# A change to a kernel

A Trainium2 kernel in Tile. Each change is traced through the code before it is run; then its result is given, and at the end why.

## The inputs

From the reference program:

~~~python
D_MODEL = 1024
BATCH = 1
SEQ = 1024
DEPTH = 1
CHUNK = 64
Q_BLOCK = 128
CONV_WIDTH = D_MODEL // 2
CONV_K = 3
DA_HEADS = 4
DA_HEAD_DIM = 64
DA_V_DIM = 2 * DA_HEAD_DIM
DA_QK_WIDTH = 2 * DA_HEADS * DA_HEAD_DIM
DA_V_WIDTH = DA_HEADS * DA_V_DIM
D_FF = 2816
ROPE_THETA = 10000.0
NORM_EPS = 1e-6
LAMBDA_STD = 0.1
IN_SPLITS = [CONV_WIDTH, CONV_WIDTH, CONV_WIDTH, DA_QK_WIDTH, DA_QK_WIDTH, DA_V_WIDTH, D_MODEL, D_MODEL]
IN_WIDTH = sum(IN_SPLITS)
kernel_name = "hybrid_conv_diffattn_macaron_block"
_drawn_inputs = setup_inputs
def setup_inputs(seed: int = 0) -> dict:
    key = jax.random.key(seed)
    ks = jax.random.split(key, 24)
    f32 = jnp.float32
    def w(k, shape, fan_in):
        return jax.random.normal(k, shape, f32) * (fan_in ** -0.5)
    def gain(k, shape):
        return 1.0 + 0.02 * jax.random.normal(k, shape, f32)
    L = DEPTH
    return {
        "x": jax.random.normal(ks[0], (BATCH, SEQ, D_MODEL), f32),
        "norm_ffn1": gain(ks[1], (L, D_MODEL)),
        "ffn1_gate": w(ks[2], (L, D_MODEL, D_FF), D_MODEL),
        "ffn1_up": w(ks[3], (L, D_MODEL, D_FF), D_MODEL),
        "ffn1_down": w(ks[4], (L, D_FF, D_MODEL), D_FF),
        "norm_mix": gain(ks[5], (L, D_MODEL)),
        "w_in": w(ks[6], (L, D_MODEL, IN_WIDTH), D_MODEL),
        "b_gate": 0.01 * jax.random.normal(ks[7], (L, 2 * D_MODEL), f32),
        "conv_w": w(ks[8], (L, CONV_K, CONV_WIDTH), CONV_K),
        "w_conv_out": w(ks[9], (L, CONV_WIDTH, D_MODEL), CONV_WIDTH),
        "lambda_q1": LAMBDA_STD * jax.random.normal(ks[10], (L, DA_HEAD_DIM), f32),
        "lambda_k1": LAMBDA_STD * jax.random.normal(ks[11], (L, DA_HEAD_DIM), f32),
        "lambda_q2": LAMBDA_STD * jax.random.normal(ks[12], (L, DA_HEAD_DIM), f32),
        "lambda_k2": LAMBDA_STD * jax.random.normal(ks[13], (L, DA_HEAD_DIM), f32),
        "subln_g": gain(ks[14], (L, DA_V_DIM)),
        "w_attn_out": w(ks[15], (L, DA_V_WIDTH, D_MODEL), DA_V_WIDTH),
        "w_o": w(ks[16], (L, D_MODEL, D_MODEL), D_MODEL),
        "norm_ffn2": gain(ks[17], (L, D_MODEL)),
        "ffn2_gate": w(ks[18], (L, D_MODEL, D_FF), D_MODEL),
        "ffn2_up": w(ks[19], (L, D_MODEL, D_FF), D_MODEL),
        "ffn2_down": w(ks[20], (L, D_FF, D_MODEL), D_FF),
        "norm_final": gain(ks[21], (D_MODEL,)),
    }
def setup_inputs(seed=0):
    import zlib
    import numpy as np
    out = dict(_drawn_inputs(seed))
    spreads = {}
    factors = {'norm_ffn1': 4.77,
     'b_gate': 26.346,
     'lambda_q1': 200.0,
     'subln_g': 41.768,
     'norm_ffn2': 21.657,
     'norm_final': 20.915,
     'lambda_q2': 43.28,
     'lambda_k2': 8.0}
    for name, (base, spread) in spreads.items():
        noise = np.random.default_rng([zlib.crc32(name.encode()), seed]).standard_normal(out[name].shape)
        drawn = base * np.exp(spread * noise) if base else spread * noise
        out[name] = __import__('jax').numpy.asarray(drawn.astype(out[name].dtype))
    for name, factor in factors.items():
        out[name] = (out[name] * factor).astype(out[name].dtype)
    return out
~~~

## The kernel

This version passes the check below.

~~~python
import math
from collections import deque
from contextlib import ExitStack
import numpy as np
import concourse.bass as bass
import concourse.tile as tile
from concourse import mybir
from concourse._compat import with_exitstack
from concourse.masks import make_identity
F32 = mybir.dt.float32
F32R = mybir.dt.float32r
AF = mybir.ActivationFunctionType
ALU = mybir.AluOpType
AX = mybir.AxisListType
P = 128
SEQ = 1024
TH = 512
D = 1024
DFF = 2816
NFP = DFF // 256
NWP = 20
EPS = 1e-6
HEADS = 4
LAM_INIT = 0.8 - 0.6 * math.exp(-0.3 * 0)
NEG_BIG = -1.5e38
C_G1, C_GM, C_G2, C_GF = 0, 8, 16, 24
C_BG = 32
C_CW = 48
C_SUB = 60
C_LAM = 61
C_N = 61 + 256
SCHEME = {
    1: (((0, 0, 1), (1, 1, 1)), ((0, 0, 1), (1, 1, 1)), ((0, 0, 1), (1, 1, 1))),
    2: (((1, 0, 1), (1, 1, 1)), ((0, 0, 1),), ((1, 0, 1), (1, 1, -1))),
    3: (((0, 0, 1),), ((0, 1, 1), (1, 1, -1)), ((0, 1, 1), (1, 1, 1))),
    4: (((1, 1, 1),), ((1, 0, 1), (0, 0, -1)), ((0, 0, 1), (1, 0, 1))),
    5: (((0, 0, 1), (0, 1, 1)), ((1, 1, 1),), ((0, 0, -1), (0, 1, 1))),
    6: (((1, 0, 1), (0, 0, -1)), ((0, 0, 1), (0, 1, 1)), ((1, 1, 1),)),
    7: (((0, 1, 1), (1, 1, -1)), ((1, 0, 1), (1, 1, 1)), ((0, 0, 1),)),
}
ORDER_PAIR = (2, 4, 5, 3, 1, 7, 6)
ORDER_RES = (5, 3, 1, 7, 4, 2, 6)
class Blocks:
    def __init__(self, k, nk):
        self.k, self.nk = k, nk
        self.q = [[None, None], [None, None]]
        self.made = {}
        self.left = {}
    def tiles(self, i):
        k = self.k
        if i not in self.made:
            self.made[i] = (k.t("Q", [P, self.nk, TH], F32R), k.t("Q", [P, self.nk, TH], F32R))
        hi, lo = self.made[i]
        def one(c):
            k.combo(SCHEME[i][1], lambda kk, t: self.q[kk][t][:, c, :], hi[:, c], lo[:, c], k.b_hi_act, k.b_lo_pool, "b")
        return [lambda c=c: one(c) for c in range(self.nk)]
    def plan(self, i):
        if i in self.left or i in self.made:
            return
        self.left[i] = deque()
        def first():
            self.left[i].extend(self.tiles(i))
        self.left[i].append(None)
        def step():
            l = self.left[i]
            if not l:
                return
            if l[0] is None:
                l.popleft()
                first()
            l.popleft()()
        for _ in range(self.nk):
            self.k.bg.append(step)
        self.step = step
    def get(self, i):
        if i not in self.left and i not in self.made:
            self.plan(i)
        l = self.left[i]
        if l and l[0] is None:
            l.popleft()
            l.extend(self.tiles(i))
        while l:
            l.popleft()()
        return self.made[i]
class K:
    BUFS = {"Q": 18, "A": 4, "F": 4, "C": 9, "Sa": 2, "Sb": 2}
    AHEAD = 4
    BG = 4
    add_pool = 0.7
    lo_pool = 0.25
    b_lo_pool = 0.25
    b_hi_act = 0.7
    def __init__(self, ctx, tc, io):
        self.tc = tc
        self.nc = tc.nc
        self.io = io
        self.n = 0
        ep = lambda **kw: ctx.enter_context(tc.tile_pool(**kw))
        self.sb = ep(name="sb", bufs=1)
        self.psum = ep(name="psum", bufs=1, space=bass.MemoryType.PSUM)
        self.dram = ep(name="dram", bufs=1, space=bass.MemoryType.DRAM)
        self.acc = {}
        self.queue = deque()
        self.bg = deque()
        self.rot = self.na = 0
        self.half = None
    def t(self, tag, shape, dtype=F32, bufs=None):
        self.n += 1
        return self.sb.tile(shape, dtype, tag=tag, name=f"{tag}_{self.n}", bufs=bufs or self.BUFS.get(tag, 1))
    def C(self, dtype=F32):
        return self.t("C", [P, TH], dtype)
    PS_BUFS = {"ps": 2, "sc": 2, "ot": 1, "at": 1}
    def ps(self, tag="ps"):
        self.n += 1
        w = SEQ if tag == "sc" else TH
        return self.psum.tile([P, w], F32, tag=tag, name=f"{tag}_{self.n}", bufs=self.PS_BUFS[tag])
    def psd(self):
        kind = ("ps", "sc", "half", "at", "ot", "sc", "half", "ps")[self.rot % 8]
        self.rot += 1
        if kind == "half":
            return self.half
        r = self.ps(kind)
        if kind == "sc":
            self.half = r[:, TH:]
            return r[:, :TH]
        return r
    def dt(self, name, shape):
        return self.dram.tile(shape, F32, tag=name, name=name)
    def submit(self, prep, run):
        self.queue.append((run, prep()))
        if len(self.queue) > self.AHEAD:
            self.step()
    def step(self):
        run, a = self.queue.popleft()
        run(a)
    def flush(self):
        while self.queue:
            self.step()
        self.rot, self.half = 0, None
    def background(self, n=None):
        for _ in range(min(len(self.bg), n or self.BG)):
            self.bg.popleft()()
    def share(self, key, frac):
        a = self.acc.get(key, 0.0) + frac
        hit = a >= 1.0 - 1e-9
        self.acc[key] = a - 1.0 if hit else a
        return hit
    def tt(self, out, a, b, op, pool=0.0, key="tt"):
        e = self.nc.gpsimd if self.share(key, pool) else self.nc.vector
        e.tensor_tensor(out, a, b, op)
    def split(self, src, hi, lo, hi_act=1.0, lo_pool=0.0, key="s"):
        if self.share(key + "h", hi_act):
            self.nc.scalar.copy(hi, src)
        else:
            self.nc.vector.tensor_copy(hi, src)
        self.tt(lo, src, hi.bitcast(F32), ALU.subtract, lo_pool, key + "l")
    def combo(self, terms, get, hi, lo, hi_act, lo_pool, key):
        a = get(terms[0][0], terms[0][1])
        if len(terms) == 2:
            b = get(terms[1][0], terms[1][1])
            s = self.t("S" + key, [P, TH])
            n = 1
            for d in a.shape[1:]:
                n *= d
            s = s[:, :n]
            if len(a.shape) == 3:
                s = s.rearrange("p (a b) -> p a b", b=a.shape[2])
            self.tt(s, a, b, ALU.add if terms[1][2] > 0 else ALU.subtract, self.add_pool, "add")
            a = s
        self.split(a, hi, lo, hi_act, lo_pool, key)
    def make_a(self, i, get, nk):
        self.na += 1
        o = self.t("AF"[self.na % 2], [P, 2, nk, P], F32R)
        self.combo(SCHEME[i][0], get, o[:, 0], o[:, 1], 1.0, self.lo_pool, "a")
        return o
    def mm3(self, ps, a, b, nk):
        hi, lo = b
        mm = self.nc.tensor.matmul
        for k in range(nk):
            mm(ps, a[:, 0, k], hi[:, k], start=k == 0, stop=False)
            mm(ps, a[:, 0, k], lo[:, k], start=False, stop=False)
            mm(ps, a[:, 1, k], hi[:, k], start=False, stop=k == nk - 1)
    def load_raw(self, src):
        r = self.t("Q", [P, 2, 8, P])
        self.nc.sync.dma_start(r, src)
        return r
    def pair_jobs(self, raw, B, done, order=ORDER_PAIR):
        nc = self.nc
        left, C = {}, {}
        for i in order:
            for (o, t, s) in SCHEME[i][2]:
                left[o, t] = left.get((o, t), 0) + 1
        def job(n, i):
            def prep():
                return self.make_a(i, lambda o, k: raw[:, o, 4 * k : 4 * k + 4, :], 4)
            def run(a):
                b = B.get(i)
                ps = self.psd()
                self.mm3(ps, a, b, 4)
                if n + 1 < len(order):
                    B.plan(order[n + 1])
                self.background()
                for (o, t, s) in SCHEME[i][2]:
                    if (o, t) not in C:
                        C[o, t] = self.C()
                        if s > 0:
                            nc.scalar.copy(C[o, t], ps)
                        else:
                            nc.scalar.mul(C[o, t], ps, -1.0)
                    else:
                        nc.vector.tensor_tensor(C[o, t], C[o, t], ps, ALU.add if s > 0 else ALU.subtract)
                    left[o, t] -= 1
                    if left[o, t] == 0:
                        done(o, t, C[o, t])
            return prep, run
        return [job(n, i) for n, i in enumerate(order)]
    def two(self, a, b, first):
        if first:
            return [a[0], b[0], a[1], b[1]] + a[2:] + b[2:]
        return [x for ab in zip(a, b) for x in ab]
    def res_chunk(self, B, Wq, h, nk, scale, done=None, pre=None):
        nc = self.nc
        last = {}
        for i in ORDER_RES:
            for (o, t, s) in SCHEME[i][2]:
                last[o, t] = i
        def job(n, i, j):
            def prep():
                if n == 0 and j == 0:
                    B.get(i)
                if j == 0 and n + 1 < 7:
                    B.plan(ORDER_RES[n + 1])
                return self.make_a(i, lambda o, k: Wq[o][k][:, :nk, j * P : (j + 1) * P], nk)
            def run(a):
                b = B.get(i)
                ps = self.psd()
                self.mm3(ps, a, b, nk)
                self.background(2 if done is None else None)
                for (o, t, s) in SCHEME[i][2]:
                    hs = h[o][t][:, j, :]
                    nc.vector.scalar_tensor_tensor(hs, ps, scale * s, hs, ALU.mult, ALU.add)
                    if done is not None and last[o, t] == i:
                        done(o, t, j)
            return prep, run
        for n, i in enumerate(ORDER_RES):
            if n == 4 and pre is not None:
                pre()
            for j in range(4):
                self.submit(*job(n, i, j))
    def rstd(self, ps, n, width, light=False):
        nc = self.nc
        y = self.C()[:, :width]
        v = self.C()[:, :width]
        nc.scalar.activation(y, ps, AF.Abs_reciprocal_sqrt, bias=self.eps, scale=1.0 / n)
        nc.vector.tensor_scalar(v, ps, 0.5 / n, 0.5 * EPS, ALU.mult, ALU.add)
        a = self.C()[:, :width]
        if light:
            nc.scalar.activation(a, y, AF.Square)
            nc.gpsimd.tensor_tensor(v, a, v, ALU.mult)
        else:
            nc.vector.tensor_tensor(a, y, y, ALU.mult)
            nc.vector.tensor_tensor(v, a, v, ALU.mult)
        nc.vector.scalar_tensor_tensor(a, v, -1.5, y, ALU.add, ALU.mult)
        return a
    def setup(self):
        nc = self.nc
        self.cst = self.t("cst", [P, C_N])
        nc.sync.dma_start(self.cst, self.io["consts"])
        self.ones = self.t("ones", [P, P])
        nc.vector.memset(self.ones, 1.0)
        self.eps = self.t("eps", [P, 1])
        nc.vector.memset(self.eps, EPS)
        self.ng = self.t("ng", [P, 32])
        nc.vector.tensor_scalar(self.ng, self.cst[:, 0:32], -1.0, None, ALU.mult)
    def ffn_loads(self, wg, wu):
        return [self.load_raw(wg[0]), self.load_raw(wu[0])]
    def ffn_in(self, raws, B, wg, wu, gd):
        nc = self.nc
        for j in range(NFP):
            rg, ru = raws
            G = {}
            def gate_done(o, t, c, G=G):
                G[o, t] = c
                nc.scalar.activation(c, c, AF.Silu)
            def up_done(o, t, c, G=G, j=j):
                g = G[o, t]
                self.tt(g, g, c, ALU.mult, 0.75, "gu")
                nc.sync.dma_start(gd[o][t][:, j, :], g)
            jobs = self.two(self.pair_jobs(rg, B, gate_done), self.pair_jobs(ru, B, up_done),
                            False)
            for n, (p, r) in enumerate(jobs):
                if n == 2 and j + 1 < NFP:
                    raws = [self.load_raw(wg[j + 1]), self.load_raw(wu[j + 1])]
                self.submit(p, r)
    CH = ((0, 4), (4, 8), (8, 11))
    def ffn_out(self, hsrc, gd, wd, done, pre=None):
        nc = self.nc
        h = [[None, None], [None, None]]
        for c, (j0, j1) in enumerate(self.CH):
            nk = j1 - j0
            B = Blocks(self, nk)
            Wq = [[None, None], [None, None]]
            for i in ORDER_RES:
                for (k, t, s) in SCHEME[i][1]:
                    if B.q[k][t] is None:
                        B.q[k][t] = self.t("Q", [P, nk, TH])
                        nc.sync.dma_start(B.q[k][t], gd[k][t][:, j0:j1, :])
                for (o, k, s) in SCHEME[i][0]:
                    if Wq[o][k] is None:
                        Wq[o][k] = self.t("Q", [P, nk, TH])
                        nc.sync.dma_start(Wq[o][k], wd[k, o, :, j0:j1, :])
                for (o, t, s) in SCHEME[i][2]:
                    if h[o][t] is None:
                        h[o][t] = self.t("Q", [P, 4, TH])
                        nc.sync.dma_start(h[o][t], hsrc[o][t])
            if c == len(self.CH) - 1:
                done.h = h
                self.res_chunk(B, Wq, h, nk, 0.5, done, pre)
            else:
                self.res_chunk(B, Wq, h, nk, 0.5)
    def load_h(self, src):
        h = [[None, None], [None, None]]
        for t in range(2):
            for o in range(2):
                h[o][t] = self.t("Q", [P, 4, TH])
                self.nc.sync.dma_start(h[o][t], src[o][t])
        return h
class Finish:
    def __init__(self, k, gcol, spill):
        self.k, self.gcol, self.spill = k, gcol, spill
        self.h = None
        self.st, self.cnt = {}, {0: 0, 1: 0}
        self.B = Blocks(k, 4)
    def __call__(self, o, t, j):
        k, nc = self.k, self.k.nc
        src = self.h[o][t][:, j, :]
        sq = k.C()
        nc.scalar.activation(sq, src, AF.Square)
        if t not in self.st:
            self.st[t] = sq
        else:
            k.tt(self.st[t], self.st[t], sq, ALU.add)
        if self.B.q[o][t] is None:
            self.B.q[o][t] = k.t("Q", [P, 4, TH])
        c = self.gcol + 4 * o + j
        nc.scalar.activation(self.B.q[o][t][:, j, :], src, AF.Copy, scale=k.ng[:, c : c + 1])
        if self.spill is not None and j == 3:
            nc.sync.dma_start(self.spill[o][t], self.h[o][t])
        self.cnt[t] += 1
        if self.cnt[t] == 8:
            k.bg.append(lambda: self.scale(t))
            for a in range(2):
                for b in range(4):
                    k.bg.append(lambda a=a, b=b: self.apply(t, a, b))
            self.after(t)
    def scale(self, t):
        k = self.k
        ps = k.psd()
        k.nc.tensor.matmul(ps, k.ones, self.st[t], start=True, stop=True)
        self.r = k.rstd(ps, D, TH)
    def apply(self, t, a, b):
        u = self.B.q[a][t][:, b, :]
        self.k.tt(u, u, self.r, ALU.mult, 0.35, "u")
    def after(self, t):
        for i in (2, 4) if t == 0 else (5,):
            self.B.plan(i)
class FinishMix(Finish):
    def __init__(self, k, gcol, spill):
        super().__init__(k, gcol, spill)
        self.ud = {x: k.dt(f"ud{x[0]}{x[1]}", [P, 4, TH]) for x in ((0, 1), (1, 0))}
    def apply(self, t, a, b):
        super().apply(t, a, b)
        if a != t:
            self.k.nc.sync.dma_start(self.ud[a, t][:, b, :], self.B.q[a][t][:, b, :])
class FinishOut(Finish):
    def apply(self, t, a, b):
        super().apply(t, a, b)
        self.k.nc.sync.dma_start(self.k.io["out"][a, t, :, b, :], self.B.q[a][t][:, b, :])
    def after(self, t):
        pass
class Mixer:
    def __init__(self, k):
        self.k = k
        d = k.dt
        self.qk = {(w, p): d(f"qk{w}{p}", [4, 64, SEQ]) for w in "qk" for p in range(2)}
        self.vd = [d(f"vd{h}", [P, SEQ]) for h in range(HEADS)]
        self.yd = [[d(f"yd{a}{t}", [P, 2, TH]) for t in range(2)] for a in range(2)]
        self.od = [[d(f"od{a}{t}", [P, 2, TH]) for t in range(2)] for a in range(2)]
        self.gd = [[d(f"gd{w}{j}", [P, 4, TH]) for j in range(4)] for w in range(2)]
        self.zd = [d(f"zd{j}", [P, SEQ]) for j in range(4)]
    def constants(self):
        k, nc = self.k, self.k.nc
        self.ident = k.t("ident", [P, P])
        make_identity(nc, self.ident)
        mm = k.C()
        nc.gpsimd.memset(mm[:, 0:192], 0.0)
        nc.gpsimd.memset(mm[0:1, 0:64], 1.0)
        nc.gpsimd.memset(mm[0:1, 128:192], NEG_BIG)
        self.mask = k.t("msk", [P, 192], F32R)
        nc.vector.tensor_copy(self.mask, mm[:, 0:192])
        lam = k.C()
        lv = k.cst[:, C_LAM : C_LAM + 256]
        nc.vector.tensor_tensor(lam[:, 0:64], lv[:, 0:64], lv[:, 64:128], ALU.mult)
        nc.vector.tensor_tensor(lam[:, 64:128], lv[:, 128:192], lv[:, 192:256], ALU.mult)
        ls = k.t("lams", [P, 4])
        nc.vector.tensor_reduce(ls[:, 0:2], lam[:, 0:128].rearrange("p (a b) -> p a b", b=64), AX.X, ALU.add)
        nc.scalar.activation(ls[:, 2:4], ls[:, 0:2], AF.Exp)
        self.nlam = k.t("nlam", [P, 1])
        nc.vector.tensor_tensor(self.nlam, ls[:, 3:4], ls[:, 2:3], ALU.subtract)
        nc.vector.tensor_scalar(self.nlam, self.nlam, LAM_INIT, None, ALU.subtract)
        self.gsub = k.t("gsub", [P, 1])
        nc.vector.tensor_scalar(self.gsub, k.cst[:, C_SUB : C_SUB + 1], -(1.0 - LAM_INIT), None, ALU.mult)
    def rope_done(self, which, p):
        k, nc = self.k, self.k.nc
        X = {}
        def done(o, t, c):
            X[o, t] = c
            if (1 - o, t) not in X:
                return
            x1, x2 = X[0, t], X[1, t]
            cos, sin = self.cs[:, 0, t * TH : (t + 1) * TH], self.cs[:, 1, t * TH : (t + 1) * TH]
            b, d = k.C(), k.C()
            tt = lambda *a: k.tt(*a, 0.5, "rope")
            tt(b, x2, sin, ALU.mult)
            tt(d, x1, sin, ALU.mult)
            tt(x1, x1, cos, ALU.mult)
            tt(x2, x2, cos, ALU.mult)
            tt(x1, x1, b, ALU.subtract)
            tt(x2, x2, d, ALU.add)
            dst = self.qk[which, p]
            for hh, x in ((0, x1), (1, x2)):
                for c4 in range(4):
                    nc.sync.dma_start(dst[c4, 32 * hh : 32 * hh + 32, t * TH : (t + 1) * TH], x[32 * c4 : 32 * c4 + 32, :])
        return done
    def v_done(self, p):
        def done(o, t, c):
            self.k.nc.sync.dma_start(self.vd[2 * p + o][:, t * TH : (t + 1) * TH], c)
        return done
    def conv_done(self, j):
        k, nc = self.k, self.k.nc
        X, Z = {}, {}
        def done(o, t, c):
            X[o, t] = c
            if (1 - o, t) not in X:
                return
            z = Z[t] = k.t("C", [P, TH + 2])
            k.tt(z[:, 2:], X[1, t], X[0, t], ALU.mult, 1.0, "z")
            if len(Z) < 2:
                return
            nc.gpsimd.memset(Z[0][:, 0:2], 0.0)
            nc.vector.tensor_copy(Z[1][:, 0:2], Z[0][:, TH:])
            w = lambda a: k.cst[:, C_CW + 3 * j + a : C_CW + 3 * j + a + 1]
            for th in range(2):
                zc, z = X[0, th], Z[th]
                nc.scalar.mul(zc, z[:, 2:], w(2))
                nc.vector.scalar_tensor_tensor(zc, z[:, 1 : TH + 1], w(1), zc, ALU.mult, ALU.add)
                nc.vector.scalar_tensor_tensor(zc, z[:, 0:TH], w(0), zc, ALU.mult, ALU.add)
                nc.sync.dma_start(self.zd[j][:, th * TH : (th + 1) * TH], zc)
        return done
    def bg_done(self, jp):
        k, nc = self.k, self.k.nc
        def done(o, t, c):
            zc = k.C()
            nc.sync.dma_start(zc, self.zd[2 * jp + o][:, t * TH : (t + 1) * TH])
            k.tt(c, c, zc, ALU.mult, 1.0, "bg")
            nc.sync.dma_start(self.yd[jp][t][:, o, :], c)
        return done
    def gate_bias(self, w, j, o):
        c = C_BG + 8 * w + j + 4 * o
        return self.k.cst[:, c : c + 1]
    def gate_done(self, w, j):
        k, nc = self.k, self.k.nc
        def done(o, t, c):
            if w == 0:
                nc.scalar.activation(c, c, AF.Sigmoid, bias=self.gate_bias(w, j, o))
            nc.sync.dma_start(self.gd[w][j][:, 2 * o + t, :], c)
        return done
    PAIRS = ([("k", 0), ("q", 0), ("v", 0), ("k", 1), ("q", 1), ("v", 1)]
             + [("c", 0), ("c", 1), ("b", 0), ("c", 2), ("c", 3), ("b", 1)]
             + [("g", 0, j) for j in range(4)] + [("g", 1, j) for j in range(4)])
    def loads(self):
        k = self.k
        r = [k.load_raw(k.io["w_in"][0]), k.load_raw(k.io["w_in"][1])]
        self.cs = k.t("Q", [P, 2, SEQ])
        k.nc.sync.dma_start(self.cs, k.io["rope"])
        return r
    def jobs(self, idx, raw, B):
        pr = self.PAIRS[idx]
        done = {"k": lambda: self.rope_done("k", pr[1]), "q": lambda: self.rope_done("q", pr[1]),
                "v": lambda: self.v_done(pr[1]), "c": lambda: self.conv_done(pr[1]),
                "b": lambda: self.bg_done(pr[1]), "g": lambda: self.gate_done(pr[1], pr[2])}[pr[0]]()
        return self.k.pair_jobs(raw, B, done)
    def head(self, h):
        k, nc = self.k, self.k.nc
        p, c0 = h // 2, 2 * (h % 2)
        kst = k.t("Q", [P, 2, SEQ], F32R)
        v = k.t("Q", [P, 2, 8, P], F32R)
        self.kv[h] = (kst, v)
        for s in range(2):
            kds = []
            for a in range(2):
                kd = k.C()
                for r in range(2):
                    nc.sync.dma_start(kd[64 * r : 64 * r + 64, :], self.qk["k", p][c0 + s][:, a * TH : (a + 1) * TH])
                kds.append(kd)
            yield
            for a, kd in enumerate(kds):
                ks = kst[:, s, a * TH : (a + 1) * TH]
                nc.scalar.copy(ks, kd)
                nc.gpsimd.tensor_tensor(ks[64:128], kd[64:128], ks[64:128].bitcast(F32), ALU.subtract)
                yield
        vraws = []
        for a in range(2):
            vraws.append(k.C())
            nc.sync.dma_start(vraws[a], self.vd[h][:, a * TH : (a + 1) * TH])
        yield
        for a, vraw in enumerate(vraws):
            tp = k.ps("at")
            for b in range(4):
                nc.tensor.transpose(tp[:, b * P : (b + 1) * P], vraw[:, b * P : (b + 1) * P], self.ident)
            src = tp.rearrange("p (b n) -> p b n", n=P)
            k.split(src, v[:, 0, 4 * a : 4 * a + 4], v[:, 1, 4 * a : 4 * a + 4], 1.0, 0.0, "v")
            yield
    def load_q(self, h, qp):
        k, nc = self.k, self.k.nc
        p, c0 = h // 2, 2 * (h % 2)
        qraw = k.t("C", [P, 2, 256])
        for r in range(2):
            nc.sync.dma_start(qraw[64 * r : 64 * r + 64], self.qk["q", p][c0 : c0 + 2, :, qp * 256 : (qp + 1) * 256].rearrange("s f n -> f s n"))
        qs = self.qs[h, qp] = k.t("A", [P, 2, 2, 256], F32R)
        yield
        nc.scalar.copy(qs[:, 0], qraw)
        nc.gpsimd.tensor_tensor(qs[:, 1], qraw, qs[:, 0].bitcast(F32), ALU.subtract)
    def score(self, h, qp, qb, s):
        k, nc = self.k, self.k.nc
        qs, kst = self.qs[h, qp], self.kv[h][0]
        n = (2 * qp + qb + 1) * P
        sc = k.ps("sc")
        for a in range(0, n, TH):
            w = min(TH, n - a)
            for hl in range(2):
                nc.tensor.matmul(sc[:, a : a + w], qs[:, hl, s, qb * P : (qb + 1) * P], kst[:, s, a : a + w],
                                 start=hl == 0, stop=hl == 1 and a + w < n)
        nc.tensor.matmul(sc[:, n - 64 : n], self.mask[:, 0:128], self.mask[:, 128:192], start=False, stop=True)
        self.sc[h, qp, qb, s] = sc[:, :n]
    def peak(self, h, qp, qb, s):
        k, nc = self.k, self.k.nc
        sc = self.sc[h, qp, qb, s]
        if s == 0:
            self.e[h, qp, qb] = k.t("Q", [P, 2, SEQ]), k.t("sm", [P, 8], bufs=4)
        sm = self.e[h, qp, qb][1]
        nc.vector.tensor_reduce(sm[:, s : s + 1], sc, AX.X, ALU.max)
    def expo(self, h, qp, qb, s):
        k, nc = self.k, self.k.nc
        sc = self.sc.pop((h, qp, qb, s))
        e, sm = self.e[h, qp, qb]
        nc.scalar.mul(sm[:, 2 + s : 3 + s], sm[:, s : s + 1], -0.125)
        nc.scalar.activation(e[:, s, : sc.shape[1]], sc, AF.Exp, bias=sm[:, 2 + s : 3 + s], scale=0.125, accum_out=sm[:, 4 + s : 5 + s])
    def combine(self, h, qp, qb):
        k, nc = self.k, self.k.nc
        e, sm = self.e[h, qp, qb]
        n = (2 * qp + qb + 1) * P
        nc.vector.reciprocal(sm[:, 6:8], sm[:, 4:6])
        nc.vector.tensor_tensor(sm[:, 7:8], sm[:, 7:8], self.nlam, ALU.mult)
        nc.gpsimd.tensor_scalar(e[:, 0, :n], e[:, 0, :n], sm[:, 6:7], 1.0, ALU.mult, ALU.mult)
        nc.vector.scalar_tensor_tensor(e[:, 0, :n], e[:, 1, :n], sm[:, 7:8], e[:, 0, :n], ALU.mult, ALU.add)
    def turn(self, h, qp, i):
        k, nc = self.k, self.k.nc
        if i > qp:
            return
        tp = k.ps("at").rearrange("p (b q n) -> p b q n", b=2, q=2)
        for b in range(2):
            for qb in range(2):
                if not (i == qp and b == 1 and qb == 0):
                    e = self.e[h, qp, qb][0]
                    nc.tensor.transpose(tp[:, b, qb], e[:, 0, (2 * i + b) * P : (2 * i + b + 1) * P], self.ident)
        self.tp[h, qp, i] = tp
    def turned(self, h, qp, i):
        k = self.k
        if i > qp:
            return
        tp = self.tp.pop((h, qp, i))
        at = self.at[h, qp, i] = k.t("A", [P, 2, 2, 2, P], F32R)
        if i == qp:
            for b in range(2):
                k.split(tp[:, b, b:], at[:, 0, b, b:], at[:, 1, b, b:], 1.0, 0.0, "at")
            for qb in range(2):
                self.e.pop((h, qp, qb))
        else:
            k.split(tp, at[:, 0], at[:, 1], 1.0, 0.0, "at")
    def av(self, h, qp, i):
        k, nc = self.k, self.k.nc
        if i > qp:
            return
        at = self.at.pop((h, qp, i))
        v = self.kv[h][1]
        if i == 0:
            self.ot[h, qp] = k.ps("ot")[:, :256]
        ot = self.ot[h, qp]
        for b in range(2):
            f = 1 if i == qp and b == 1 else 0
            for m, (x, y) in enumerate(((0, 0), (0, 1), (1, 0))):
                nc.tensor.matmul(ot[:, f * P :], v[:, x, 2 * i + b], at[:, y, b, f:].rearrange("p q n -> p (q n)"),
                                 start=i == 0 and b == 0 and m == 0, stop=i == qp and b == 1 and m == 2)
    def result(self, h, qp):
        k, nc = self.k, self.k.nc
        osb = k.C()[:, :256]
        nc.scalar.activation(osb, self.ot.pop((h, qp)), AF.Copy)
        q0 = (qp % 2) * 256
        nc.sync.dma_start(self.od[h // 2][qp // 2][:, h % 2, q0 : q0 + 256], osb)
    def attend(self, fill, late):
        self.tp, self.at, self.ot = {}, {}, {}
        units = [(h, qp) for h in range(HEADS) for qp in (range(4) if h % 2 == 0 else range(3, -1, -1))]
        for _ in self.head(0):
            pass
        for _ in self.load_q(*units[0]):
            pass
        empty = iter(())
        nxt = empty
        last = None
        for n in range(len(units) + 2):
            u = units[n] if n < len(units) else None
            p = units[n - 1] if 0 < n <= len(units) else None
            on = lambda f, x, *a: f(*x, *a) if x is not None else None
            ql = self.load_q(*units[n + 1]) if n + 1 < len(units) else empty
            if n % 4 == 1 and n // 4 + 1 < HEADS:
                nxt = self.head(n // 4 + 1)
            next(nxt, None)
            if n >= 13:
                next(late, None)
            next(ql, None)
            on(self.score, u, 0, 0)
            fill()
            on(self.peak, u, 0, 0)
            on(self.expo, u, 0, 0)
            on(self.score, u, 0, 1)
            if last is not None:
                self.av(*last, last[1])
                self.result(*last)
            on(self.peak, u, 0, 1)
            on(self.turn, p, 0)
            on(self.turned, p, 0)
            on(self.expo, u, 0, 1)
            fill()
            next(nxt, None)
            if n >= 13:
                next(late, None)
            on(self.score, u, 1, 0)
            on(self.turn, p, 1)
            on(self.peak, u, 1, 0)
            on(self.turned, p, 1)
            on(self.expo, u, 1, 0)
            if p is not None and p[1] > 0:
                self.av(*p, 0)
            fill()
            next(ql, None)
            on(self.score, u, 1, 1)
            on(self.turn, p, 2)
            on(self.peak, u, 1, 1)
            on(self.turned, p, 2)
            on(self.combine, u, 0)
            on(self.expo, u, 1, 1)
            if p is not None and p[1] > 1:
                self.av(*p, 1)
            fill()
            on(self.turn, p, 3)
            on(self.turned, p, 3)
            if p is not None and p[1] > 2:
                self.av(*p, 2)
            on(self.combine, u, 1)
            next(nxt, None)
            if n >= 13:
                next(late, None)
            last = p
    def plain(self, idxs, f):
        k, nc = self.k, self.k.nc
        H = {(0, 0): f.B.get(2), (1, 1): f.B.get(5)}
        for x in ((1, 0), (0, 1)):
            u = k.t("Q", [P, 4, TH])
            nc.sync.dma_start(u, f.ud[x])
            hi, lo = k.t("Q", [P, 4, TH], F32R), k.t("Q", [P, 4, TH], F32R)
            for c in range(4):
                k.split(u[:, c], hi[:, c], lo[:, c], 0.7, 0.5, "pl")
            H[x] = hi, lo
        todo = [(i, o) for i in idxs for o in range(2)]
        raw = {}
        def weights(i, o):
            if i not in raw:
                raw[i] = k.load_raw(k.io["w_in"][i])
            r = []
            for kk in range(2):
                a = k.t("F", [P, 2, 4, P], F32R)
                k.split(raw[i][:, o, 4 * kk : 4 * kk + 4, :], a[:, 0], a[:, 1], 1.0, 0.5, "pw")
                r.append(a)
            return r
        ws = weights(*todo[0])
        yield
        late = None
        for n, (i, o) in enumerate(todo):
            a = ws
            _, w, j = self.PAIRS[i]
            for t in range(2):
                ps = k.ps()
                c = 0
                for kk in range(2) if t == 0 else (1, 0):
                    hi, lo = H[kk, t]
                    for q in range(4):
                        for x, y in ((0, hi), (0, lo), (1, hi)):
                            nc.tensor.matmul(ps, a[kk][:, x, q], y[:, q], start=c == 0, stop=c == 23)
                            c += 1
                        if q == 1 and late is not None:
                            late()
                            late = None
                        if q % 2:
                            yield
                def late(ps=ps, o=o, t=t, w=w, j=j):
                    g = k.C()
                    nc.scalar.copy(g, ps)
                    nc.sync.dma_start(self.gd[w][j][:, 2 * o + t, :], g)
                if t == 0 and n + 1 < len(todo):
                    ws = weights(*todo[n + 1])
                if t == 1 and o == 0 and i + 1 in idxs:
                    raw[i + 1] = k.load_raw(k.io["w_in"][i + 1])
        late()
    def split_y(self, src):
        k = self.k
        r = k.t("Q", [P, 2, 2, TH], F32R)
        for j in range(2):
            k.split(src[:, j], r[:, 0, j], r[:, 1, j], 0.7, 0.4, "y")
        return r
    def merge(self, w, yq, wsrc, m):
        k, nc = self.k, self.k.nc
        def weights(j, o):
            raw = k.t("C", [P, 4, P])
            nc.sync.dma_start(raw, wsrc[j][:, o])
            a = k.t("F", [P, 2, 4, P], F32R)
            k.split(raw, a[:, 0], a[:, 1], 1.0, 0.5, "ma")
            return a
        def gates(j, o, t):
            g = k.C()
            nc.sync.dma_start(g, self.gd[w][j][:, 2 * o + t, :])
            if w == 1:
                nc.scalar.activation(g, g, AF.Sigmoid, bias=self.gate_bias(w, j, o))
            return g
        todo = [(j, o) for j in range(4) for o in range(2)]
        G = 2
        ws = {x: weights(*x) for x in todo[:G]}
        for n in range(0, len(todo), G):
            for t in range(2):
                for i, (j, o) in enumerate(todo[n : n + G]):
                    g = gates(j, o, t)
                    a = ws[j, o] if t == 0 else ws.pop((j, o))
                    ps = k.ps()
                    c = 0
                    for kk in range(4):
                        if c == 6:
                            yield
                        b = yq[kk // 2][t]
                        for x, y in ((0, 0), (0, 1), (1, 0)):
                            nc.tensor.matmul(ps, a[:, x, kk], b[:, y, kk % 2], start=c == 0, stop=c == 11)
                            c += 1
                    if t == 1 and n + G < len(todo):
                        ws[todo[n + G + i]] = weights(*todo[n + G + i])
                    ms = m[o][t][:, j]
                    if w == 0:
                        nc.scalar.copy(ms, ps)
                        nc.gpsimd.tensor_tensor(ms, ms, g, ALU.mult)
                    else:
                        nc.vector.tensor_tensor(g, ps, g, ALU.mult)
                        k.tt(ms, ms, g, ALU.add, 0.5, "ms")
                    yield
    NPLAIN = 4
    def run(self, raws, f, load_h, done, pre):
        k, nc, io = self.k, self.k.nc, self.k.io
        B = f.B
        self.constants()
        self.kv, self.qs, self.e, self.sc = {}, {}, {}, {}
        raws = list(raws)
        ns = NWP - self.NPLAIN
        def project(jobs):
            for n, (p, r) in enumerate(jobs):
                if n == 2 and len(raws) < ns:
                    raws.append(k.load_raw(io["w_in"][len(raws)]))
                k.submit(p, r)
        project(k.two(self.jobs(0, raws[0], B), self.jobs(1, raws[1], B), True))
        for idx in range(2, ns):
            project(self.jobs(idx, raws[idx], B))
        k.flush()
        ET = mybir.EngineType
        with k.tc.manual_schedule(engines={ET.PE, ET.DVE, ET.Activation, ET.Pool}):
            m = [[k.t("Q", [P, 4, TH]) for t in range(2)] for a_ in range(2)]
            yq = [[None, None], [None, None]]
            def values():
                for t in range(2):
                    for a in range(2):
                        yq[a][t] = k.t("Q", [P, 2, 2, TH], F32R)
                        y = [k.C(), k.C()]
                        for j in range(2):
                            nc.sync.dma_start(y[j], self.yd[a][t][:, j])
                        yield
                        for j in range(2):
                            k.split(y[j], yq[a][t][:, 0, j], yq[a][t][:, 1, j], 1.0, 1.0, "y")
            oq = [[None, None], [None, None]]
            def normed():
                for t in (1, 0):
                    ys, pss = {}, {}
                    for a in range(2):
                        oq[a][t] = k.t("Q", [P, 2, 2, TH], F32R)
                        for j in range(2):
                            ys[a, j] = k.C()
                            nc.sync.dma_start(ys[a, j], self.od[a][t][:, j])
                    yield
                    for x, y in ys.items():
                        sq = k.C()
                        nc.scalar.activation(sq, y, AF.Square)
                        pss[x] = k.psd()
                        nc.tensor.matmul(pss[x], k.ones, sq, start=True, stop=True)
                        yield
                    for (a, j), y in ys.items():
                        r = k.rstd(pss[a, j], P, TH, True)
                        nc.vector.scalar_tensor_tensor(y, y, self.gsub, r, ALU.mult, ALU.mult)
                        k.split(y, oq[a][t][:, 0, j], oq[a][t][:, 1, j], 1.0, 0.0, "oq")
                        yield
            def filling():
                yield from self.plain(range(ns, NWP), f)
                for _ in late:
                    pass
                yield from self.merge(0, yq, io["w_conv_out"], m)
            late = values()
            fill = filling()
            next(fill)
            self.attend(lambda: next(fill, None), late)
        k.rot, k.half = 0, None
        for _ in normed():
            next(fill, None)
            next(fill, None)
        for _ in fill:
            pass
        for _ in self.merge(1, oq, io["w_attn_out"], m):
            pass
        W = [[None, None], [None, None]]
        for o in range(2):
            for kk in range(2):
                W[o][kk] = k.t("Q", [P, 4, TH])
                nc.sync.dma_start(W[o][kk], io["w_o"][kk, o])
        done.h = load_h()
        Bm = Blocks(k, 4)
        Bm.q = m
        k.res_chunk(Bm, W, done.h, 4, 1.0, done, pre)
@with_exitstack
def block_kernel(ctx, tc, io):
    k = K(ctx, tc, io)
    quads = lambda name: [[k.dt(f"{name}{o}{t}", [P, 4, TH]) for t in range(2)] for o in range(2)]
    gquads = lambda name: [[k.dt(f"{name}{o}{t}", [P, NFP, TH]) for t in range(2)] for o in range(2)]
    h1d, h2d = quads("h1d"), quads("h2d")
    g1d, g2d = gquads("g1d"), gquads("g2d")
    xq = [[io["x"][o, t] for t in range(2)] for o in range(2)]
    raws = {}
    h = k.load_h(xq)
    k.setup()
    raws[1] = k.ffn_loads(io["ffn1_gate"], io["ffn1_up"])
    f = Finish(k, C_G1, None)
    f.h = h
    for t in range(2):
        for o in range(2):
            for j in range(4):
                f(o, t, j)
        if t == 0:
            k.background(100)
    k.ffn_in(raws[1], f.B, io["ffn1_gate"], io["ffn1_up"], g1d)
    f = FinishMix(k, C_GM, h1d)
    mix = Mixer(k)
    k.ffn_out(xq, g1d, io["ffn1_down"], f, lambda: raws.update(m=mix.loads()))
    f2 = Finish(k, C_G2, h2d)
    mix.run(raws["m"], f, lambda: k.load_h(h1d), f2,
            lambda: raws.update(f2=k.ffn_loads(io["ffn2_gate"], io["ffn2_up"])))
    k.ffn_in(raws["f2"], f2.B, io["ffn2_gate"], io["ffn2_up"], g2d)
    f = FinishOut(k, C_GF, None)
    k.ffn_out(h2d, g2d, io["ffn2_down"], f)
    k.flush()
    k.background(100)
def _pairs(w, cols):
    kt = w.shape[0] // P
    a = w.reshape(kt, P, -1, P)[:, :, cols]
    a = a.reshape(kt, P, len(cols) // 2, 2, P)
    return np.ascontiguousarray(a.transpose(2, 1, 3, 0, 4))
def _quads(w):
    kt = w.shape[0] // P
    a = w.reshape(2, kt // 2, P, 2, TH)
    return np.ascontiguousarray(a.transpose(0, 3, 2, 1, 4))
def _cols(v):
    return v.reshape(-1, P).T
def _rope():
    p = (10000.0 ** (np.arange(0, 64, 2) / 64.0)).astype(np.float32)
    inv = np.float32(1.0) / p
    ang = (np.arange(SEQ, dtype=np.float32)[:, None] * inv[None, :]).astype(np.float64)
    cos, sin = np.cos(ang).astype(np.float32), np.sin(ang).astype(np.float32)
    return np.stack([np.tile(cos.T, (4, 1)), np.tile(sin.T, (4, 1))], axis=1)
def _w_in(w):
    c = {"xc": 0, "bg": 512, "cg": 1024, "q": 1536, "k": 2048, "v": 2560, "gc": 3072, "ga": 4096}
    tiles = []
    for kind, *r in Mixer.PAIRS:
        if kind in "kq":
            for half in range(2):
                tiles.append(np.concatenate([c[kind] + (4 * r[0] + i) * 64 + 32 * half + np.arange(32) for i in range(4)]))
        elif kind == "v":
            tiles += [c["v"] + (2 * r[0] + o) * P + np.arange(P) for o in range(2)]
        elif kind == "c":
            tiles += [c[n] + r[0] * P + np.arange(P) for n in ("xc", "cg")]
        elif kind == "b":
            tiles += [c["bg"] + (2 * r[0] + o) * P + np.arange(P) for o in range(2)]
        else:
            tiles += [c["gc" if r[0] == 0 else "ga"] + (r[1] + 4 * o) * P + np.arange(P) for o in range(2)]
    return _pairs(w[:, np.concatenate(tiles)], list(range(2 * NWP)))
def kernel(**inputs):
    import concourse.bacc as bacc
    from concourse.bass_utils import run_bass_kernel_spmd
    i = {n: np.asarray(a) for n, a in inputs.items()}
    seq = list(range(DFF // P))
    far = [0, 4, 1, 5, 2, 6, 3, 7]
    def down(w):
        return _quads(w.reshape(NFP, 2, P, D).transpose(1, 0, 2, 3).reshape(DFF, D))
    lam = np.concatenate([i[n][0] for n in ("lambda_q1", "lambda_k1", "lambda_q2", "lambda_k2")])
    consts = np.concatenate([
        _cols(i["norm_ffn1"][0]), _cols(i["norm_mix"][0]), _cols(i["norm_ffn2"][0]), _cols(i["norm_final"]),
        _cols(i["b_gate"][0]),
        i["conv_w"][0].reshape(3, 4, P).transpose(2, 1, 0).reshape(P, 12),
        _cols(i["subln_g"][0]),
        np.broadcast_to(lam, (P, 256)),
    ], axis=1)
    xT = i["x"][0].T
    arrays = {
        "x": xT.reshape(2, 4, P, 2, TH).transpose(0, 3, 2, 1, 4),
        "consts": consts,
        "rope": _rope(),
        "ffn1_gate": _pairs(i["ffn1_gate"][0], seq), "ffn1_up": _pairs(i["ffn1_up"][0], seq),
        "ffn1_down": down(i["ffn1_down"][0]),
        "ffn2_gate": _pairs(i["ffn2_gate"][0], seq), "ffn2_up": _pairs(i["ffn2_up"][0], seq),
        "ffn2_down": down(i["ffn2_down"][0]),
        "w_in": _w_in(i["w_in"][0]),
        "w_conv_out": _pairs(i["w_conv_out"][0], far), "w_attn_out": _pairs(i["w_attn_out"][0], far),
        "w_o": _quads(i["w_o"][0]),
    }
    arrays = {n: np.ascontiguousarray(a, dtype=np.float32) for n, a in arrays.items()}
    nc = bacc.Bacc("TRN2", target_bir_lowering=False, num_devices=1)
    io = {n: nc.dram_tensor(f"in_{n}", a.shape, F32, kind="ExternalInput").ap() for n, a in arrays.items()}
    io["out"] = nc.dram_tensor("out_0", (2, 2, P, 4, TH), F32, kind="ExternalOutput").ap()
    with tile.TileContext(nc, schedule_with_timeline_sim=True) as tc:
        block_kernel(tc, io)
    r = run_bass_kernel_spmd(nc, [{f"in_{n}": a for n, a in arrays.items()}], core_ids=[0])
    o = r.results[0]["out_0"]
    out = o.transpose(0, 3, 2, 1, 4).reshape(D, SEQ).T
    return np.ascontiguousarray(out).reshape(1, SEQ, D)
~~~

## The check

Each version is built for the chip and then run in the instruction-level simulator with its race detector on. The run must end, and the outputs must be finite and agree with the reference within bounds. A version can fail by a data race, a semaphore race, a deadlock, NaN or inf, wrong values, a read of memory that it has not written, or a refusal by the build. The simulator fills memory that was never written with NaN and refuses most reads of bytes that still belong to an earlier tile. Tile gives a tile its slot at its first write; tiles of one tag take their slots in the order in which the code first writes them, while other ready work may be reordered; a deadlock over slots is found when the kernel is built.

## Change 1, to the kernel above

~~~diff
--- before.py
+++ after.py
@@ -83,7 +83,7 @@
             l.popleft()()
         return self.made[i]
 class K:
-    BUFS = {"Q": 18, "A": 4, "F": 4, "C": 9, "Sa": 2, "Sb": 2}
+    BUFS = {"Q": 18, "A": 4, "F": 4, "C": 9, "Sa": 3, "Sb": 1}
     AHEAD = 4
     BG = 4
     add_pool = 0.7
~~~

### Trace

1. The diff has one hunk, in `K.BUFS`: `"Sa"` goes from 2 to 3 slots and `"Sb"` from 2 to 1. Both are SBUF tags of pool `sb`. No shape, index, PSUM bank or explicit semaphore changes.

2. Who uses these tags? Only `combo` does, through `s = self.t("S" + key, [P, TH])`. It is called by `make_a` with key `"a"` and by `Blocks.tiles` with key `"b"`. The `split` keys `"v"`, `"at"`, `"pl"`, `"pw"`, `"ma"`, `"y"` and `"oq"` go straight to `split`, which allocates nothing. `t` picks the count by `bufs or self.BUFS.get(tag, 1)`, so the new numbers take effect.

3. Space: each S tile is `[P, TH]` fp32, 512 × 4 = 2048 bytes per partition. Before: 2 + 2 slots, 8192 bytes. After: 3 + 1 slots, 8192 bytes. The total does not move, so the change adds no pressure on SBUF.

4. Does any piece of code hold two Sb tiles at once? In `combo`, `self.tt(s, a, b, ...)` writes the tile. Then `split` reads it twice: `nc.scalar.copy(hi, src)` or `nc.vector.tensor_copy(hi, src)`, then `self.tt(lo, src, hi.bitcast(F32), ALU.subtract, ...)`. After that `a = s` is local and dies. Nothing stores `s`. One Sb tile live in code order is the maximum.

5. Loop by hand, i=3 with nk=4, where `SCHEME[3][1]` has two terms. c=0: s0 takes the only slot, then hi0 and lo0 are written. c=1: the `tt` for s1 must wait until the copy and the subtract on s0 are done. c=2 repeats this, and c=3 waits on s2. Each wait points only at instructions written earlier. Block 2 has one term and takes no Sb slot; blocks 3, 4, 6, 7 and 1 take one per c. With nk=3 in the last `ffn_out` chunk there are three trips.

6. Does the wait carry across engines? The add may be on Pool or DVE (`add_pool = 0.7`), hi on ACT or DVE, lo on Pool or DVE. Reuse of the slot is a write after reads that may sit on another queue. Tile generates those waits when a slot passes to a new tile; no manual semaphore covers S tiles. The race question closes there.

7. Could the single slot close a cycle? s0 holds Sb while hi waits for a Q slot, because `self.made[i]` tiles are first written by c=0's split. The Q slot is released by matmuls or reads of older tiles. Those are earlier in the code and need only Sb tiles earlier still, which are first written, and therefore served, before s0. A later Sb tile cannot overtake s0, since tiles of one tag are first written in code order. All edges run backwards in code order.

8. Interleaving through `k.bg`: `background` pops whole `step` closures, and each runs one complete `one(c)`. So two blocks' closures may alternate in code, yet each closure's s is finished before the next closure's s. `Finish.after` plans blocks 2 and 4 for t=0 and 5 for t=1; the same holds there. `get` drains the remaining closures one after another.

9. Sa at three slots: `make_a` writes s, then `o[:, 0]` and `o[:, 1]`, and drops s. An extra slot only weakens waits. The view `s[:, :n]` has n=512 for nk=4 and 384 for nk=3, matching `a.shape`; those lines are untouched.

10. Does the `manual_schedule` region, where issue order is pinned, need an Sb tile? `plain` calls `f.B.get(2)` and `f.B.get(5)`, whose `[1]` entries have one term, so no S is taken. `fill` and `late` use `split` only. `k.res_chunk` with `Bm` runs after the `with` block. Even an S combo there would obey step 4.

11. Values: the `share` accumulators are keyed independently of slot counts, so the engine choice, operands and arithmetic are unchanged. hi is written before lo reads `hi.bitcast(F32)`, as before. Nothing becomes unwritten.

12. Weighing: no fault found. The riskiest access is the `tt` that writes s for c+1 into the one Sb slot while a Pool subtract may still read c's tile; Tile's slot-release wait closes it, and the lifetime in `combo` (one tile, fully consumed) rules out a slot deadlock. The likely cost is lost overlap between consecutive B combos. The forecast is a pass.

Verdict before the run: it passes the check (chance of passing: 96 in 100).

### Result

The version passed the check.

## Why change 1 passed

A near version deadlocked:

~~~text
DeadlockException: Deadlock detected!
Tile at_1036_6052 (needed by I-6053, InstMatmult from kernel.py::180) is waiting for a slot of tag 'at' of pool 'psum' (bufs=1); all of that tag's slots are held by at_1006_5860.
Tile C_999_5806 (needed by I-5808, InstTensorTensor from kernel.py::150) is waiting for a slot of tag 'C' of pool 'sb' (bufs=8); all of that tag's slots are held by C_947_5572, C_948_5574, C_951_5598, C_952_5600, C_958_5628, C_962_5653, C_971_5692, C_998_5805.
[cut]
~~~

From that version to this one:

~~~diff
--- before.py
+++ after.py
@@ -84,5 +84,5 @@
         return self.made[i]
 class K:
-    BUFS = {"Q": 18, "A": 4, "F": 4, "C": 8, "Sa": 3, "Sb": 2}
+    BUFS = {"Q": 18, "A": 4, "F": 4, "C": 9, "Sa": 3, "Sb": 1}
     AHEAD = 4
     BG = 4
~~~

The change moves one slot from `Sb` to `Sa`. It could most easily break in `combo`: with one `Sb` slot, a second live tile would deadlock. `s` is local. `self.tt(s, a, b, ...)` writes it and `self.split(a, hi, lo, hi_act, lo_pool, key)` reads it in the same call, so one slot is enough. The release waits come from Tile.

The near version differs in two entries of the line, and its message names tag `C` with `bufs=8`, not `Sb`. The likely site is `rope_done` in the first projection. `two(..., True)` puts two jobs of each pair first, then the rest of the first pair. When that pair finishes block 7 it holds four accumulators, and the other pair holds three from blocks 2 and 4. Seven plus `b` makes the eight holders (C_947 up to C_998), and `d`, C_999, is the ninth. `b` is freed only by `tt(x1, x1, b, ALU.subtract)`. That follows `tt(x1, x1, cos, ALU.mult)`, which must wait for `tt(d, x1, sin, ALU.mult)`. The other pair's three wait for later matmuls. So `"C": 9` fits exactly; change 1 leaves it alone. The `at` wait is likely a consequence. The rule comes from the code and the message.

On a chip. No chip run of this version is shown, and a pass in the simulator leaves that open.

The trace in hindsight. The forecast was right. Step 4 decided it: one `Sb` tile live per `combo` call. The numbers recount: 8192 bytes before and after, blocks 1, 3, 4, 6 and 7 with two terms, n of 512 and 384. Step 7 rested on a guess: that every reader which frees a Q slot is earlier in the code assumes the 18 Q slots hold all live tiles, and the trace did not count them. The pass settles that doubt for this version. The trace did not count `C`, whose peak is exactly nine at the rope step; the change leaves that entry alone.

To carry over. When a change shifts slots between tags, check for each reduced tag how many of its tiles are live before the first can be released. Where jobs are interleaved, count the accumulators of every open job plus the scratch tiles, as the `C` tag needs here.
